# A change to a kernel

A Trainium2 kernel in raw Bass. Each change is traced through the code before it is run; then its result is given, and at the end why.

## The inputs

From the reference program:

~~~python
D_MODEL = 1024
BATCH = 1
SEQ = 256
DEPTH = 4
N_MIXERS = 3
N_A = (DEPTH + 2) // 3
N_B = (DEPTH + 1) // 3
N_C = DEPTH // 3
EPS = 1e-6
GM_CHUNK = 128
GM_GROUPS = 8
GM_INNER = 2 * D_MODEL
GM_GROUP_DIM = GM_INNER // GM_GROUPS
MLA_HEADS = 8
MLA_Q_RANK = D_MODEL // 4
MLA_KV_RANK = D_MODEL // 8
MLA_NOPE = 128
MLA_ROPE = 64
MLA_V = 128
ROPE_THETA = 10000.0
ATTN_BLOCK = 128
HG_HEADS = 8
HG_DK = 128
HG_DV = D_MODEL // HG_HEADS
HG_CHUNK = 64
FF_DIM = 2816
CONV_W = 3
DEPTH_2 = 2
D_MIX = D_MODEL
GROUP_DIM = 64
W_A = D_MIX // 4
W_SSD = D_MIX // 2
W_CONF = D_MIX - W_A - W_SSD
A_CONV = 3
SSD_HEAD_DIM = 64
SSD_HEADS = W_SSD // SSD_HEAD_DIM
SSD_GROUPS = 2
SSD_STATE = 128
SSD_CONV = 4
SSD_CHUNK = 128
SSD_XBC = W_SSD + 2 * SSD_GROUPS * SSD_STATE
CONF_KERNEL = 31
IN_COLS = 3 * W_A + W_SSD + SSD_XBC + SSD_HEADS + 2 * W_CONF
D_FF = ((8 * D_MODEL // 3 + 127) // 128) * 128
N_EXPERTS = 8
TOP_K = 2
D_FF_EXPERT = 7 * D_MODEL // 2
MOE_BLOCK = 128
EPS_2 = 1e-5
def setup_inputs(seed=0):
    out = dict(first_inputs(seed))
    for name, value in second_inputs(seed + 1).items():
        if name != "x":
            out[name + "_2"] = value
    return out
def setup_inputs(seed=0):
    import zlib
    import numpy as np
    out = dict(_drawn_inputs(seed))
    spreads = {}
    factors = {'conf_ln_g_2': 3.507,
     'conf_ln_b_2': 4.223,
     'norm_final_2': 8.125,
     'mla_q_norm_g': 3.006,
     'ssd_norm_w_2': 3.172,
     'norm_ffn_2': 2.934}
    for name, (base, spread) in spreads.items():
        noise = np.random.default_rng([zlib.crc32(name.encode()), seed]).standard_normal(out[name].shape)
        drawn = base * np.exp(spread * noise) if base else spread * noise
        out[name] = __import__('jax').numpy.asarray(drawn.astype(out[name].dtype))
    for name, factor in factors.items():
        out[name] = (out[name] * factor).astype(out[name].dtype)
    return out
~~~

## The kernel

This version passes the check below. Parts that the changes do not touch are left out, as marked.

~~~python
from contextlib import ExitStack
import concourse.bass as bass
from concourse import mybir
import numpy as np
F32 = mybir.dt.float32
I32 = mybir.dt.int32
ALU = mybir.AluOpType
ACT = mybir.ActivationFunctionType
AX_X = mybir.AxisListType.X
P = 128
TOK = 256
D = 1024
KD = D // P
# ... lines 14 to 17 left out
GM_INNER, GM_GROUPS = 2048, 8
KG = GM_INNER // P
HEADS = 8
Q_RANK, KV_RANK, NOPE, ROPE = 256, 128, 128, 64
# ... lines 22 to 24 left out
SSD_HEADS, SSD_GROUPS = 8, 2
CONF_KERNEL = 31
# ... lines 27 to 50 stand in the diff
NEG = -1e30
RING = 4
# ... lines 53 to 57 left out
FIRST_PARTS = [(0, 2), (2, 4), (4, 6), (6, 7), (7, 8)]
SLABS = {
    "gm_in": (2 * GM_INNER // 256, 16), "gm_out": (8, 16),
    "mla_a": (3, 16), "mla_qb": (2, 16), "mla_kvb": (1, 16), "mla_o": (4, 16),
    "hg_in": (16, 16), "hg_o": (4, 16), "ff_up": (KF, 16), "ff_down": (16, KF // 2),
# ... lines 63 to 72 stand in the diff
    return RANK_UNITS[r] if isinstance(r, int) and r < RANKS else LOOP_UNITS
# ... lines 74 to 77 left out
        bank, held, n = {}, {}, 0
        for step in [None] + list(expert_order()) + ["end"]:
# ... lines 80 to 98 left out
        self.slots, self.units, self.part_count, self.side = slot, made, parts, n
# ... lines 100 to 120 left out
def column_layout():
    at, n = {}, 0
# ... lines 123 to 130 left out
    ]:
        at[name] = n
        n += cols
    return at, n
# ... lines 135 to 142 stand in the diff
    def __init__(self, sem):
        self.sem = sem
        self.seen = {}
        self.made = 0
    def tick(self):
        self.made += 1
        return self.sem
    def own(self, eng):
        eng.wait_ge(self.sem, self.made)
    def wait(self, eng, n=1):
        self.seen[eng] = self.seen.get(eng, 0) + n
        eng.wait_ge(self.sem, self.seen[eng])
    def now(self, eng):
        return self.seen.get(eng, 0)
    def skip(self, eng, n):
        self.seen[eng] = self.seen.get(eng, 0) + n
def build(nc, ins, out, stages=STAGES):
    order = program_order(stages)
    first_slab, n = {}, 0
    for sec in order:
        first_slab[sec] = n
        n += SLABS[sec[0]][0]
    with ExitStack() as ctx:
        def sb(name, shape, dt=F32):
            return ctx.enter_context(nc.sbuf_tensor(name, shape, dt))
        def sem(name):
            return ctx.enter_context(nc.semaphore(name))
        ring = sb("ring", [P, RING, SLAB_TILES * P])
        X = sb("X", [P, KD, TOK])
        HT = sb("HT", [P, 2 * KD, TOK])
        H, T = HT[:, 0:KD, :], HT[:, KD:2 * KD, :]
        C = sb("C", [P, 4, 2, TOK])
        A = sb("A", [P, 32, TOK])
        B = sb("B", [P, 64, TOK])
        R = sb("R", [P, TOK])
        S = sb("S", [P, 2, TOK])
        dg = sb("dg", [P, 2, P])
        UW = sb("UW", [P, KD * (TOK + 4) + 2 * GM_GROUPS * P])
# ... lines 181 to 185 left out
        vec = sb("vec", [P, NCOL])
        con = sb("con", [P, NCONST])
# ... lines 188 to 194 left out
        passes = sb("passes", [P, 7, ENTRIES + 1])
        plan_i = sb("plan_i", [P, ENTRIES + 1], I32)
        ps = [ctx.enter_context(nc.psum_tensor(f"ps{i}", [P, 512], F32)) for i in range(8)]
# ... lines 198 to 200 left out
        ones = con[:, CONST["ones"]:CONST["ones"] + P]
        fold = con[:, CONST["fold"]:CONST["fold"] + P]
        mean = con[:, CONST["mean"]:CONST["mean"] + P]
        ones_wide = con[:, CONST["ones"]:CONST["ones"] + TOK]
        def V(name, i=0, n=1):
            return vec[:, COL[name] + i:COL[name] + i + n]
# ... lines 207 to 222 left out
        slab_done = sem("slab_done")
        pe_done = Count(sem("pe_done"))
# ... lines 225 to 227 left out
        dve_step = Count(sem("dve_step"))
        act_done = Count(sem("act_done"))
# ... lines 230 to 233 left out
        sq_ready = Count(sem("sq_ready"))
# ... lines 235 to 263 left out
        g_ready = Count(sem("g_ready"))
# ... lines 265 to 270 stand in the diff
        gate_done = sem("gate_done")
        h_made = sem("h_made")
        h_turned = sem("h_turned")
        side_done = sem("side_done")
        side_taken = sem("side_taken")
        gates_put = sem("gates_put")
        put_done = sem("put_done")
        y_done = sem("y_done")
# ... lines 279 to 332 left out
        place = B[:, 20, :].rearrange("p (t c) -> p t c", t=2)
        gplace = [B[:, 21, :].rearrange("p (t c) -> p t c", t=2), dtw[:, :].rearrange("p (t c) -> p t c", t=2)]
        gplace_t = [B[:, 22, :], R[:, :]]
        y_slot = [B[:, 24:28, :].rearrange("p a c -> p (a c)"), cact[:, :]]
# ... lines 337 to 361 stand in the diff
            if isinstance(r, int):
# ... lines 363 to 368 left out
        def slots_before(r, c):
            if isinstance(r, int):
                return counts.slot[r, c]
            return r * SLOTS + (UP_SLOTS if c == "down" else sum(n for n, _ in UP_CHUNKS[:c]))
        def side_before(r):
            return r * LOOP_SIDE + (counts.side - RANKS * LOOP_SIDE)
# ... lines 375 to 380 stand in the diff
            n = SLABS[name][0]
# ... lines 382 to 384 left out
        before, total = {}, dict(freed)
# ... lines 386 to 398 left out
        slabs_before_moe = n
        @block.sync
        def _(sp):
# ... lines 402 to 407 left out
            for k in range(KD):
                sp.dma_start(B[:, 8 * k:8 * k + 8, :].rearrange("p (q a) t -> p q (a t)", q=2), first_pairs[k])\
                  .then_inc(ada_first[k], 16)
                lo, hi = FIRST_PARTS[parts]
# ... lines 412 to 416 left out
            for name, use in order:
# ... lines 418 to 426 left out
                if g0 == 0:
                    sp.dma_start(flat_c, src[RING]).then_inc(w_ready[0], 16)
                    for b in range(1, RING):
                        sp.wait_ge(slab_done, b + 1)
                        sp.dma_start(ring[:, b, 0:tiles * P], src[RING + b]).then_inc(w_ready[b], 16)
                    sp.dma_start(wsbs[:, :], ins["spatial"][:, 0, :]).then_inc(spatial_ready, 16)
                    sp.dma_start(vec[:, VEC_FIRST:NCOL], ins["vectors"][:, VEC_FIRST:NCOL]).then_inc(vec_rest, 16)
                    s = 2 * RING
                rounds = (n - s) // RING
                if rounds > 1:
                    with sp.Fori(0, rounds) as i:
                        for b in range(RING):
                            g = g0 + s + b
                            sp.wait_ge(slab_done, i * RING + (g - RING + 1))
                            sp.dma_start(ring[:, g % RING, 0:tiles * P],
                                         src[i * RING + (use * n + s + b)]).then_inc(w_ready[g % RING], 16)
                    s += rounds * RING
                if g0 == 0:
                    sp.dma_start(con[:, CONST_FIRST:NCONST], ins["constants"][:, CONST_FIRST:NCONST]).then_inc(con_rest, 16)
                    sp.dma_start(posi[:, :], ins["positions"]).then_inc(positions_ready, 16)
                for t in range(s, n):
                    g = g0 + t
# ... lines 449 to 454 stand in the diff
                for j in range(count):
                    n = first + j
# ... lines 457 to 475 stand in the diff
                e = sp.value_load(plan_i[0:1, bass.ds(r, 1)], min_val=0, max_val=EXPERTS - 1)
                for c in (0, 1, 2, 3, "down"):
                    slots(r, c, e)
            h_ready.wait(sp, h_total - KD)
            for m in range(4):
                h_ready.wait(sp, 2)
                sp.dma_start(out[:, 2 * m:2 * m + 2, :], H[:, 2 * m:2 * m + 2, :]).then_inc(out_done, 16)
            sp.wait_ge(out_done, 64)
        @block.gpsimd
        def _(pool):
            pool.wait_ge(slab_done, RING)
# ... lines 487 to 491 left out
            for i in range(DEPTH - 1):
                pool.wait_ge(slab_done, first_slab[("ff_up", i)])
# ... lines 494 to 501 left out
        def _(pe):
# ... lines 503 to 863 left out
            def hybrid(i):
# ... lines 865 to 964 left out
                for m in range(4):
# ... lines 966 to 968 left out
                    for j in range(2):
                        bank = ps[7][:, 0:TOK] if m == 3 and j else ps[m][:, j * TOK:(j + 1) * TOK]
                        for n, k in enumerate([2, 3, 4, 5, 0, 1, 6, 7]):
                            if m == 0 and j == 0:
                                if k in (2, 0):
                                    y_made.wait(pe)
# ... lines 975 to 981 stand in the diff
            def moe(_):
# ... lines 983 to 988 left out
                last.then_inc(pe_done.sem, 1)
                banks_back("moe")
                summed(5)
                def token_rows(t):
# ... lines 993 to 1008 stand in the diff
                        pe.wait_ge(moe_ready[n % BUFFERS], 16 * (n // BUFFERS + 1))
                    else:
                        pe.wait_ge(moe_ready[n % BUFFERS], r * (16 * SLOTS // BUFFERS) + 16 * (n // BUFFERS + 1))
                def bank_back(kind, which, part):
                    pe.wait_ge(side_taken, counts.needs[kind, which, part])
                def gather(r, loop=False):
                    nu = LOOP_UNITS if loop else units_of(r)
                    pe.wait_ge(put_done, r + 1)
# ... lines 1017 to 1029 left out
                def flip(b, r=None):
# ... lines 1031 to 1039 left out
                def scatter(b, r=None):
# ... lines 1041 to 1045 left out
                    for m in range(4):
# ... lines 1047 to 1055 left out
                        last.then_inc(side_done, 1)
# ... lines 1057 to 1065 left out
                def up(r, c):
                    nu, loop = units_of(r), not isinstance(r, int)
                    hg = gathered[1] if loop else gathered[tokens_of[r]]
                    slots, width = UP_CHUNKS[c]
                    per = KD // slots
                    n = sum(k for k, _ in UP_CHUNKS[:c]) if loop else counts.slot[r, c]
                    for j in range(slots):
                        slot_ready(r, n)
                        slot = slot_of[n % BUFFERS]
# ... lines 1075 to 1080 stand in the diff
                                pe.wait_ge(h_made, made_before(r, c - 1) + (u + 1))
                            elif j == 0 and not loop and counts.bank_made[r, c][u]:
# ... lines 1083 to 1097 left out
                def down(r):
                    nu, loop = units_of(r), not isinstance(r, int)
# ... lines 1100 to 1145 left out
        def _(act):
            af = nc.scalar.activation
            ends = []
            def step(ins):
                ins.then_inc(act_step.tick(), 1)
                act_step.own(act)
# ... lines 1152 to 1337 left out
            def hgrn(_):
# ... lines 1339 to 1406 left out
                for b in range(4):
                    pe_done.wait(act)
                    ins = af(B[:, 16 + 2 * b:18 + 2 * b, :].rearrange("p a t -> p (a t)"), ps[4 + b][:, :], ACT.Ln,
                             bias=eps[:, 0:1], scale=1.0 / P)
                step(ins)
                for b in range(4):
                    af(B[:, 16 + 2 * b:18 + 2 * b, :], B[:, 16 + 2 * b:18 + 2 * b, :], ACT.Exp, scale=-0.5)\
                        .then_inc(act_done.tick(), 1)
                pair_out(15, ACT.Silu, B[:, 30:32, :].rearrange("p a t -> p (a t)"))
            def hybrid(i):
                sec, g0 = ("hy_in", i), first_slab[("hy_in", i)]
                d0 = before[sec]["dve"]
                def last_taps(t, k0):
                    act.wait_ge(slab_done, g0 + t + 1)
                    for j in range(2):
                        w = COL["conv_ssd"] + (i * 8 + k0 + j) * 5
                        ins = af(B[:, 4 + k0 + j, :], ps[t % 4][:, j * TOK:(j + 1) * TOK], ACT.Identity,
                                 bias=vec[:, w + 4:w + 5], scale=vec[:, w + 3:w + 4])
                    ins.then_inc(tap_ready.tick(), 1)
                def decays(q):
# ... lines 1427 to 1433 stand in the diff
                step(af(B[:, 20, :], B[:, 20, :], ACT.Exp))
                af(small[:, 0:1], V("a_log", i), ACT.Exp)
                af(B[:, 20, :], B[:, 20, :], ACT.Ln, bias=ones[:, 0:1]).then_inc(act_done.tick(), 1)
                last_taps(2, 4)
                pe_act.wait(act)
                af(B[:, 22:24, :].rearrange("p a t -> p (a t)"), ps[4][:, :], ACT.Copy).then_inc(act_done.tick(), 1)
                last_taps(3, 6)
                act.wait_ge(free_dve, d0 + 3)
                af(B[:, 16:20, :], B[:, 8:12, :], ACT.Silu).then_inc(act_pe.tick(), 1)
# ... lines 1443 to 1449 left out
                af(B[:, 12:16, :], B[:, 4:8, :], ACT.Silu).then_inc(act_pe.tick(), 1)
# ... lines 1451 to 1455 left out
                af(small[:, 24:28], ps[4][:, 0:4], ACT.Sqrt, bias=eps[:, 1:2], scale=D / 256)\
                    .then_inc(act_done.tick(), 1)
# ... lines 1458 to 1460 left out
                af(small[:, 28:30], ps[7][:, 0:2], ACT.Sqrt, bias=eps[:, 1:2], scale=D / W_CONF)\
# ... lines 1462 to 1475 stand in the diff
                ins.then_inc(act_pe.tick(), 1)
                dve_act.wait(act)
                af(small[:, 40:42], small[:, 38:40], ACT.Exp).then_inc(act_done.tick(), 1)
                def gates(r, c):
                    nu, width = units_of(r), UP_CHUNKS[c][1]
                    for u in range(nu):
                        if u == nu - 1:
                            act.wait_ge(moe_used, slots_before(r, c) + UP_CHUNKS[c][0])
                        else:
                            act.wait_ge(up_done, parts_before(r, c) + (u + 1))
                        af(gate_buf[u][:, 0:width // 2], ps[u][:, 0:width // 2], ACT.Silu).then_inc(gate_done, 1)
                def rows(r):
                    nu, loop = units_of(r), not isinstance(r, int)
                    bank0, at = (4, 0) if loop else (y_bank[r], batch_at(r))
                    dst = y_slot[0 if loop else flip_of[batch_of[r]]]
                    act.wait_ge(moe_used, slots_before(r, "down") + DOWN_SLOTS)
                    for g in range(4):
                        for u in range(nu):
# ... lines 1494 to 1505 stand in the diff
                    for c in range(len(UP_CHUNKS)):
# ... lines 1507 to 1512 left out
        def _(dve):
            tt, ts, stt = nc.vector.tensor_tensor, nc.vector.tensor_scalar, nc.vector.scalar_tensor_tensor
            def step(ins):
                ins.then_inc(dve_step.tick(), 1)
                dve_step.own(dve)
            def wide(ap, n):
                return ap.rearrange("p (o t) -> p o t", o=1).to_broadcast([P, n, TOK])
# ... lines 1520 to 1534 stand in the diff
            def times_gain(k, n, gain):
                for t in range(k, k + n):
                    ins = ts(X[:, t, :], X[:, t, :], vec[:, gain + t:gain + t + 1], None, ALU.mult)
# ... lines 1538 to 1553 left out
            def residual(sec, per_bank, gated, nxt, between=lambda m: None, gain=None):
                g0 = first_slab[sec]
                def add(m, k, n, bank):
                    if gated:
                        for j in range(n):
                            ins = stt(out=X[:, k + j, :], in0=bank[:, j * TOK:(j + 1) * TOK],
                                      scalar=gcol[:, k + j:k + j + 1], in1=X[:, k + j, :], op0=ALU.mult, op1=ALU.add)
                    else:
# ... lines 1562 to 1575 stand in the diff
                        gather_squares(2 * m, 2, 1)
# ... lines 1577 to 1582 left out
                    half_done.wait(dve)
# ... lines 1584 to 1591 stand in the diff
                    step(gather_squares(6, 1, 1))
# ... lines 1593 to 1595 left out
                add(3, 7, 1, ps[7]).then_inc(free_dve, 1)
# ... lines 1597 to 1604 stand in the diff
                    tt(S[:, 1, :], S[:, 1, :], T[:, 6, :], ALU.add).then_inc(sq_ready.tick(), 1)
                if ahead and nxt[0] != "moe":
                    u_tiles(nxt, 7, 1)
            def first_values(sec, shifted):
                step(nc.vector.tensor_copy(R[:, :], ps[6][:, TOK:512]))
                dve.wait_ge(slab_done, first_slab[sec] + 1)
# ... lines 1611 to 1620 left out
            def norm(kind, i):
# ... lines 1622 to 1635 left out
                for k in range(KD):
                    to = T if shift is not None else H
# ... lines 1638 to 1879 left out
            def hgrn(_):
# ... lines 1881 to 1958 left out
                def finish(b):
                    act_done.wait(dve)
# ... lines 1961 to 1973 left out
            def hybrid(i):
# ... lines 1975 to 1977 left out
                def conf_taps(n):
                    for d in range(tap[0], tap[0] + n):
# ... lines 1980 to 1989 stand in the diff
                            step(ins)
# ... lines 1991 to 2003 left out
                def differences(q):
                    pe_dve.wait(dve)
                    for h in (2 * q, 2 * q + 1):
                        b = ps[5 + 2 * (h % 2)]
                        ts(hy_l[:, h, 0:TOK], b[:, 0:TOK], hy_cols[:, 2, h:h + 1], 0.0, ALU.subtract, ALU.min)
                        ins = ts(hy_l[:, h, TOK:384], b[:, P:TOK], hy_cols[:, 3, h:h + 1], 0.0, ALU.subtract, ALU.min)
# ... lines 2010 to 2016 stand in the diff
                    diagonals(dg[:, :, :], 2, small[:, 24:26]).then_inc(diag_made.tick(), 1)
# ... lines 2018 to 2028 left out
                act_done.wait(dve)
# ... lines 2030 to 2035 left out
                act_done.wait(dve)
# ... lines 2037 to 2076 left out
                act_done.wait(dve)
                step(nc.vector.reciprocal(small[:, 24:28], small[:, 24:28]))
                diagonals(mla_dg, 4, small[:, 24:28]).then_inc(dve_pe.tick(), 1)
# ... lines 2080 to 2086 stand in the diff
                pe_dve.wait(dve)
# ... lines 2088 to 2092 left out
                act_done.wait(dve)
# ... lines 2094 to 2100 left out
                for d in range(3):
# ... lines 2102 to 2117 stand in the diff
                residual(("hy_out", i), 1, False, ("moe", 1) if i else ("swiglu", 0))
            def moe(_):
                lg, eq, one, two, l2, gt = [rt[:, n, :, :] for n in range(6)]
                m1, m2, pick = small[:, 32:34], small[:, 34:36], small[:, 36:38]
                prior = con[:, CONST["prior"]:CONST["prior"] + EXPERTS]
                prior = prior.rearrange("p (o e) -> p o e", o=1).to_broadcast([P, 2, EXPERTS])
# ... lines 2124 to 2132 left out
                pe_done.wait(dve)
                step(nc.vector.tensor_copy(lg, ps[4][:, 0:16].rearrange("p (t e) -> p t e", t=2)))
# ... lines 2135 to 2141 stand in the diff
                tt(small[:, 38:40], m2, m1, ALU.subtract)
                experts = con[:, CONST["expert"]:CONST["expert"] + EXPERTS]
# ... lines 2144 to 2149 left out
                size, rank, by_rank = temp[:, 64:72], temp[:, 72:80], temp[:, 80:88]
# ... lines 2151 to 2154 left out
                def outer(row, n=EXPERTS):
                    return row.rearrange("p (o e) -> p o e", o=1).to_broadcast([P, n, row.shape[1]])
                def inner(row, n=EXPERTS):
                    return row.rearrange("p (e o) -> p e o", o=1).to_broadcast([P, row.shape[1], n])
                def ranked(lo, hi):
                    for n in range(lo, hi):
                        ins = tt(rows[:, n, :, :], pick8, outer(facts[:, n, :]), ALU.mult)
                    step(ins)
# ... lines 2163 to 2182 stand in the diff
                                 passes[:, what + t, at], ALU.is_equal, ALU.mult)
                    return ins
                def put_tokens(r):
                    put(place, 0, units_of(r), slice(TURN[r], TURN[r] + 1)).then_inc(put_done, 1)
                def take_tokens(r, half):
                    dve.wait_ge(side_done, counts.number["gather", r, half] + 1)
                    for u in range(2 * half, min(2 * half + 2, units_of(r))):
# ... lines 2190 to 2197 stand in the diff
                step(tt(small[:, 44:46], small[:, 40:42], small[:, 42:44], ALU.mult))
                tt(one, one, each(small[:, 42:44]), ALU.mult)
# ... lines 2200 to 2211 stand in the diff
                    ins = nc.vector.tensor_copy(limit[:, c:c + 1], by_rank[:, r:r + 1])
                step(ins)
                base = con[:, CONST["base"]:CONST["base"] + nm]
# ... lines 2215 to 2231 stand in the diff
                def put_gates(b):
                    dst, at = gplace[flip_of[b]], 0
# ... lines 2234 to 2239 left out
                def mult(r, c):
                    nu, half, loop = units_of(r), UP_CHUNKS[c][1] // 2, not isinstance(r, int)
                    def turn(u):
                        dve.wait_ge(h_made, made_before(r, c) + (u + 1))
                        nc.vector.transpose(hidden_t(r, 8 * c, u, half // UNIT), hidden[u][:, 0:half]).then_inc(h_turned, 1)
# ... lines 2245 to 2255 left out
                def take_gates(b, at):
                    dve.wait_ge(side_done, at + 1)
                    nc.vector.tensor_copy(gplace_t[flip_of[b]], ps[6][:, 0:TOK]).then_inc(side_taken, 1)
                def add(at, r=None):
                    dve.wait_ge(side_taken, at)
                    for m in range(4):
                        dve.wait_ge(side_done, at + (m + 1))
                        xs = X[:, 2 * m:2 * m + 2, :].rearrange("p a t -> p (a t)")
                        tt(xs, xs, ps[7 - m % 2][:, :], ALU.add).then_inc(side_taken, 1)
                        if r is not None:
# ... lines 2266 to 2272 stand in the diff
                            for half in range((units_of(which) + 1) // 2):
                                take_tokens(which, half)
# ... lines 2275 to 2291 left out
                dve.wait_ge(plan_ready, 2)
# ... lines 2293 to 2327 left out
def lay_out(v):
# ... lines 2329 to 2377 left out
    half = ROPE // 2
# ... lines 2379 to 2407 left out
    assert [(n, COL[n]) for n in vectors] == list(COL.items())
    a["vectors"] = np.concatenate(list(vectors.values()), 1)
    s, t = np.arange(P)[:, None], np.arange(P)[None, :]
    blocks = [s == t, np.ones((P, TOK)), np.full((P, P), 1.0 / D), s <= t]
# ... lines 2412 to 2415 left out
    blocks += [np.broadcast_to(EXPERTS - np.arange(EXPERTS), (P, EXPERTS))]
    blocks += [np.broadcast_to(np.arange(EXPERTS), (P, EXPERTS))]
# ... lines 2418 to 2423 stand in the diff
    a["spatial"] = np.concatenate([ws, bs], 2).transpose(1, 0, 2)
# ... lines 2425 to 2434 left out
    ins = {k: nc.dram_tensor(k, x.shape, _mybir.dt.from_np(x.dtype), kind="ExternalInput").ap()
           for k, x in arrays.items()}
# ... lines 2437 to 2441 left out
~~~

## The check

Each version is built for the chip and then run in the instruction-level simulator with its race detector on. The run must end, and the outputs must be finite and agree with the reference within bounds. A version can fail by a data race, a semaphore race, a deadlock, NaN or inf, wrong values, a read of memory that it has not written, or a refusal by the build. The simulator fills memory that was never written with NaN and refuses most reads of bytes that still belong to an earlier tile.

## Change 1, to the kernel above

~~~diff
--- before.py
+++ after.py
@@ -27,24 +27,26 @@
 EXPERTS, EF = 8, 3584
 KE = EF // P
 UNIT = 32
-RANK_UNITS = [4, 2, 2, 3, 2, 3, 2]
-TURN = [0, 6, 5, 1, 4, 2, 3, 7]
+RANK_UNITS = [2, 3, 4, 2, 2, 3, 2]
+TURN = [0, 2, 1, 6, 4, 3, 5, 7]
 RANKS = len(RANK_UNITS)
-GROUPS = [(0, 1, 2), (3, 4), (5, 6)]
-BATCHES = [(0,), (1, 2), (3,), (5,), (4, 6)]
+GROUPS = [(0, 1), (2, 3, 4), (5, 6)]
+BATCHES = [(1,), (0, 3), (2,), (5,), (4, 6)]
 LOOP_UNITS = 2
-MORE = [(0, 128), (0, 192), (1, 96), (1, 160), (1, 224), (2, 96), (2, 160), (3, 64), (4, 64), (5, 64), (6, 64)]
+MORE = [(0, 64), (0, 128), (0, 192), (1, 128), (1, 192), (2, 96), (2, 160), (2, 224), (3, 96), (3, 160), (4, 64), (5, 64),
+        (6, 64), (7, 64)]
 ENTRIES = EXPERTS + len(MORE)
+AHEAD = 1.0e6
 UP_CHUNKS = [(4, 512), (4, 512), (4, 512), (2, 256)]
 UP_SLOTS, DOWN_SLOTS = 14, 7
 SLOTS = UP_SLOTS + DOWN_SLOTS
 SLOT = 4096
 BUFFERS = 7
 SIDE = {
-    (0, 0): [("gather", 1)], (1, 0): [("gather", 2)], (1, 1): [("flip", 0)], (2, 1): [("flip", 1)],
-    (2, 3): [("gather", 3)], (3, 0): [("gather", 4)], (3, 1): [("scatter", 0)], (4, 1): [("scatter", 1)],
-    (3, 2): [("flip", 2)], (4, 3): [("gather", 5)], (5, 0): [("gather", 6)], (5, 1): [("scatter", 2)],
-    (6, 1): [("flip", 3)], (6, "down"): [("scatter", 3), ("gather", 7), ("flip", 4)],
+    (0, 0): [("gather", 1)], (0, 1): [("gather", 2)], (1, 0): [("flip", 0)], (0, 2): [("flip", 1)],
+    (0, "down"): [("gather", 3)], (1, "down"): [("gather", 4)], (2, 0): [("scatter", 0)], (3, 0): [("flip", 2)],
+    (3, 3): [("gather", 5)], (4, 3): [("gather", 6)], (4, "down"): [("scatter", 2)], (5, 0): [("scatter", 1)],
+    (6, 0): [("flip", 3)], (5, 1): [("flip", 4)], (6, "down"): [("scatter", 3), ("gather", 7)],
 }
 LAST_BATCH = len(BATCHES) - 1
 LEVELS = [128, 64, 32, 16, 8, 4, 2, 1]
@@ -63,10 +65,14 @@
     "hy_in": (11, 16), "hy_out": (4, 16), "sw_up": (KF, 16), "sw_down": (16, KF // 2),
 }
 def expert_order():
+    yield 0, 0
     for group in GROUPS:
         for c in range(len(UP_CHUNKS)):
             for r in group:
-                yield r, c
+                if r:
+                    yield r, c
+                elif c + 1 < len(UP_CHUNKS):
+                    yield r, c + 1
         for r in group:
             yield r, "down"
 def units_of(r):
@@ -135,8 +141,9 @@
 COL, NCOL = column_layout()
 CONST = {"ident": 0, "ones": P, "mean": 3 * P, "tri": 4 * P, "mask": 5 * P, "neg": 13 * P, "sel": 14 * P,
          "iota": 22 * P, "prior": 23 * P, "expert": 23 * P + 8, "base": 23 * P + 16,
-         "nth": 23 * P + 16 + len(MORE), "fold": 23 * P + 16 + 2 * len(MORE)}
-NCONST = 24 * P + 16 + 2 * len(MORE)
+         "nth": 23 * P + 16 + len(MORE), "fold": 23 * P + 16 + 2 * len(MORE),
+         "first": 24 * P + 16 + 2 * len(MORE)}
+NCONST = 24 * P + 16 + 2 * len(MORE) + EXPERTS
 CONST_FIRST = 5 * P
 VEC_FIRST = DEPTH * 48 + DEPTH * KD
 class Count:
@@ -265,6 +272,7 @@
         act_conv = sem("act_conv")
         conv_step = sem("conv_step")
         plan_ready = sem("plan_ready")
+        u_turned = sem("u_turned")
         moe_ready = [sem(f"moe_ready{b}") for b in range(BUFFERS)]
         moe_used = sem("moe_used")
         up_done = sem("up_done")
@@ -337,25 +345,25 @@
         flat_c = C[:, :, :, :].rearrange("p a b t -> p (a b t)")
         flat_a = A[:, :, :].rearrange("p a t -> p (a t)")
         ring_flat = ring[:, :, :].rearrange("p a t -> p (a t)")
-        slot_of = [ring_flat[:, 0:SLOT], ring_flat[:, SLOT:2 * SLOT],
-                   B[:, 32:48, :].rearrange("p a t -> p (a t)"), B[:, 48:64, :].rearrange("p a t -> p (a t)"),
-                   flat_a[:, KE * P:KE * P + SLOT], HT[:, :, :].rearrange("p a t -> p (a t)"), UW[:, 0:SLOT]]
+        slot_of = [flat_a[:, KE * P:KE * P + SLOT], HT[:, :, :].rearrange("p a t -> p (a t)"),
+                   B[:, 48:64, :].rearrange("p a t -> p (a t)"), B[:, 32:48, :].rearrange("p a t -> p (a t)"),
+                   ring_flat[:, SLOT:2 * SLOT], ring_flat[:, 0:SLOT], UW[:, 0:SLOT]]
         squared = [B[:, 4 + 2 * m:6 + 2 * m, :] if m < 2 else B[:, 24 + 2 * m:26 + 2 * m, :] for m in range(4)]
         gate_buf = [flat_c[:, u * TOK:(u + 1) * TOK] for u in range(4)]
         hidden = [flat_c[:, 4 * TOK + u * TOK:4 * TOK + (u + 1) * TOK] for u in range(4)]
         counts = ExpertCounts()
         assert counts.slots == RANKS * SLOTS
         LOOP_SIDE = 6
-        tokens_of = [0, 1, 2, 0, 1, 0, 1, 1]
-        y_bank = [4, 3, 4, 4, 3, 4, 3]
-        y_bank_free = [0, 0, 1, 3, 2, 4, 5]
+        tokens_of = [2, 0, 1, 2, 0, 1, 2, 1]
+        y_bank = [3, 4, 4, 3, 4, 4, 3]
+        y_bank_free = [0, 0, 2, 1, 3, 5, 4]
         spare = [B[:, 4:8, :].rearrange("p a c -> p (a c)"), B[:, 28:32, :].rearrange("p a c -> p (a c)"),
                  con[:, CONST["mask"]:CONST["mask"] + 8 * P], con[:, CONST["sel"]:CONST["sel"] + 8 * P]]
         base_spots = [flat_a[:, u * KE * UNIT:(u + 1) * KE * UNIT] for u in range(4)]
-        spots_of = [base_spots, spare[0:2], spare[2:4], base_spots[0:3], [base_spots[3], spare[0]], base_spots[0:3],
+        spots_of = [base_spots[0:2], base_spots[2:4] + spare[0:1], base_spots, spare[0:2], spare[2:4], base_spots[0:3],
                     [base_spots[3], spare[0]]]
         batch_of = {r: b for b, rounds in enumerate(BATCHES) for r in rounds}
-        flip_of = [0, 1, 0, 0, 1]
+        flip_of = [0, 1, 0, 1, 0]
         def batch_at(r):
             return sum(RANK_UNITS[q] for q in BATCHES[batch_of[r]] if q < r)
         def made_before(r, c):
@@ -375,6 +383,7 @@
         def hidden_t(r, f, u, n=1):
             spot = (spots_of[r] if isinstance(r, int) else base_spots)[u]
             return spot[:, f * UNIT:(f + n) * UNIT]
+        squares_c = C[:, :, :, :].rearrange("p a b t -> p (a b) t")
         h_total = KD * sum(kind not in ("ada", "final_1", "moe") for kind, _ in stages)
         block = ctx.enter_context(nc.Block())
         def bank_uses(name):
@@ -449,6 +458,8 @@
                     sp.wait_ge(slab_done, g - RING + 1)
                     sp.dma_start(ring[:, g % RING, 0:tiles * P], src[use * n + t])\
                       .then_inc(w_ready[g % RING], 16)
+            last_out = first_slab[("hy_out", 1)]
+            assert last_out % RING == 2
             def slots(r, c, e):
                 at = slots_before(r, c)
                 first, count = (UP_SLOTS, DOWN_SLOTS) if c == "down" else (sum(n for n, _ in UP_CHUNKS[:c]), UP_CHUNKS[c][0])
@@ -457,19 +468,25 @@
                     b = (at + j) % BUFFERS if isinstance(r, int) else n % BUFFERS
                     if not isinstance(r, int) or at + j >= BUFFERS:
                         sp.wait_ge(moe_used, at + (j - BUFFERS + 1))
-                    elif at + j == BUFFERS - 2:
-                        sp.wait_ge(plan_ready, 2)
-                        sp.wait_ge(side_done, 1)
+                    elif at + j == 3:
+                        sp.wait_ge(slab_done, last_out + 1)
+                    elif at + j == 4:
+                        sp.wait_ge(slab_done, last_out + 2)
+                    elif at + j == 5:
+                        sp.wait_ge(slab_done, slabs_before_moe)
+                    elif at + j == 6:
+                        sp.wait_ge(u_turned, 2)
                     src = ins["w_moe_up"][e * UP_SLOTS + n] if n < UP_SLOTS else \
                         ins["w_moe_down"][e * DOWN_SLOTS + (n - UP_SLOTS)]
                     sp.dma_start(slot_of[b], src).then_inc(moe_ready[b], 16)
-            sp.wait_ge(slab_done, slabs_before_moe)
-            sp.wait_ge(plan_ready, 1)
-            for group in GROUPS:
-                chosen = {r: sp.value_load(plan_i[0:1, TURN[r]:TURN[r] + 1], min_val=0, max_val=EXPERTS - 1) for r in group}
-                for r, c in expert_order():
-                    if r in group:
-                        slots(r, c, chosen[r])
+            chosen = {0: 0}
+            for r, c in expert_order():
+                if r not in chosen:
+                    sp.wait_ge(plan_ready, 1)
+                    for q in next(group for group in GROUPS if r in group):
+                        if q:
+                            chosen[q] = sp.value_load(plan_i[0:1, TURN[q]:TURN[q] + 1], min_val=0, max_val=EXPERTS - 1)
+                slots(r, c, chosen[r])
             sp.wait_ge(plan_ready, 2)
             end = sp.value_load(plan_i[0:1, ENTRIES:ENTRIES + 1], min_val=EXPERTS, max_val=ENTRIES)
             with sp.Fori(RANKS, end) as r:
@@ -975,7 +992,7 @@
                                 elif k == 6:
                                     act_pe.wait(pe)
                             last = mm(bank, ring[:, (g0 + m) % RING, k * 256 + j * P:k * 256 + j * P + P],
-                                      B[:, 56 + k, :], start=(n == 0), stop=(n == KD - 1))
+                                      B[:, 24 + k, :], start=(n == 0), stop=(n == KD - 1))
                         if m == 3 and j == 0:
                             last.then_inc(half_done.sem, 1)
                     last.then_inc(slab_done, 1)
@@ -993,16 +1010,16 @@
                     for k in range(KD):
                         last = nc.tensor.transpose(ps[2 * t + k // 4][:, (k % 4) * P:(k % 4 + 1) * P],
                                                    U[:, k, t * P:(t + 1) * P], ident)
-                    last.then_inc(pe_done.sem, 1)
+                    last.then_inc(u_turned, 1)
                 token_rows(0)
+                token_rows(1)
                 dve_pe.wait(pe)
-                chosen = [T[:, 0, t * EXPERTS:(t + 1) * EXPERTS] for t in range(2)]
-                mm(ps[6][:, 16:24], ones, chosen[0], start=True, stop=False)
-                mm(ps[6][:, 16:24], ones, chosen[1], start=False, stop=True).then_inc(pe_done.sem, 1)
+                chosen = [flat_c[:, t * EXPERTS:(t + 1) * EXPERTS] for t in range(2)]
                 mm(ps[7][:, 0:8], tri, chosen[0], start=True, stop=True)
                 mm(ps[7][:, 8:16], ones, chosen[0], start=True, stop=False)
                 mm(ps[7][:, 8:16], tri, chosen[1], start=False, stop=True).then_inc(pe_done.sem, 1)
-                token_rows(1)
+                mm(ps[4][:, 16:24], ones, chosen[0], start=True, stop=False)
+                mm(ps[4][:, 16:24], ones, chosen[1], start=False, stop=True).then_inc(pe_done.sem, 1)
                 act_pe.wait(pe)
                 def slot_ready(r, n):
                     if isinstance(r, int):
@@ -1075,6 +1092,8 @@
                         for u in range(nu):
                             if not loop and c == 0 and j == 0 and u % 2 == 0:
                                 pe.wait_ge(side_taken, counts.number["gather", r, u // 2] + 1)
+                            if not loop and (r, c, j, u) == (2, 0, 0, 3):
+                                pe.wait_ge(y_done, 4)
                             if j == 0 and loop and c == 0 and u == 0:
                                 pe.wait_ge(h_made, made_before(r, 0))
                             elif j == 0 and loop and c:
@@ -1427,7 +1446,7 @@
                     diff_made.wait(act)
                     af(hy_l[:, 2 * q:2 * q + 2, :], hy_l[:, 2 * q:2 * q + 2, :], ACT.Exp).then_inc(act_done.tick(), 1)
                 y0_made.wait(act)
-                af(A[:, 20:22, :].rearrange("p a t -> p (a t)"), first, ACT.Sigmoid).then_inc(act_done.tick(), 1)
+                af(A[:, 0:2, :].rearrange("p a t -> p (a t)"), first, ACT.Sigmoid).then_inc(act_done.tick(), 1)
                 pe_act.wait(act)
                 af(T[:, 2, :], ps[4][:, 0:TOK], ACT.Copy).then_inc(act_pe.tick(), 1)
                 dve_act.wait(act)
@@ -1462,14 +1481,13 @@
                     .then_inc(act_done.tick(), 1)
                 dve_act.wait(act)
                 for k in range(2):
-                    ins = af(B[:, 62 + k, :], A[:, 2 + k, :], ACT.Silu, bias=V("conf_ln_b", i * 2 + k),
+                    ins = af(B[:, 30 + k, :], A[:, 2 + k, :], ACT.Silu, bias=V("conf_ln_b", i * 2 + k),
                              scale=V("conf_ln_g", i * 2 + k))
                 ins.then_inc(act_pe.tick(), 1)
             def moe(_):
                 dve_act.wait(act)
-                pe_done.skip(act, 1)
                 for t in range(2):
-                    pe_done.wait(act, 3 if t else 1)
+                    act.wait_ge(u_turned, t + 1)
                     for n in (2 * t, 2 * t + 1):
                         ins = af(B[:, 8 + 2 * n:10 + 2 * n, :].rearrange("p a t -> p (a t)"), ps[n][:, :], ACT.Identity,
                                  scale=small[:, 24 + t:25 + t])
@@ -1494,12 +1512,12 @@
                             ins = af(dst[(at + u) * UNIT:(at + u + 1) * UNIT, g * TOK:(g + 1) * TOK],
                                      ps[bank0 + u // 2][g * UNIT:(g + 1) * UNIT, (u % 2) * TOK:(u % 2 + 1) * TOK], ACT.Copy)
                         ins.then_inc(y_done, 1)
+                act.wait_ge(plan_ready, 2)
                 for r, c in expert_order():
                     if c == "down":
                         rows(r)
                     else:
                         gates(r, c)
-                act.wait_ge(plan_ready, 2)
                 end = act.value_load(plan_i[0:1, ENTRIES:ENTRIES + 1], min_val=EXPERTS, max_val=ENTRIES)
                 ends.append(end)
                 with act.Fori(RANKS, end) as r:
@@ -1520,15 +1538,15 @@
             def diagonals(dst, n, cols):
                 each = cols.rearrange("p (n o) -> p n o", o=1).to_broadcast([P, n, P])
                 return tt(dst, ident.rearrange("p (o c) -> p o c", o=1).to_broadcast([P, n, P]), each, ALU.mult)
-            def square(k, n=2):
+            def square(k, n=2, to=T):
                 xs = X[:, k:k + n, :]
-                return tt(T[:, k:k + n, :], xs, xs, ALU.mult)
-            def gather_squares(k, n, half=0):
+                return tt(to[:, k:k + n, :], xs, xs, ALU.mult)
+            def gather_squares(k, n, half=0, to=T):
                 for t in range(k, k + n):
                     if t == 0:
                         continue
-                    first = T[:, 0, :] if t == 1 else S[:, half, :]
-                    ins = tt(S[:, half, :], first, T[:, t, :], ALU.add)
+                    first = to[:, 0, :] if t == 1 else S[:, half, :]
+                    ins = tt(S[:, half, :], first, to[:, t, :], ALU.add)
                     if t < 6:
                         step(ins)
                 return ins
@@ -1562,14 +1580,15 @@
                         xs = X[:, k:k + n, :].rearrange("p a t -> p (a t)")
                         ins = tt(xs, xs, bank[:, 0:n * TOK], ALU.add)
                     return ins
+                to = squares_c if nxt[0] == "moe" else T
                 ahead = nxt[0] in ("final_1", "moe") or early(*nxt)
                 for m in range(3):
                     between(m)
                     dve.wait_ge(slab_done, g0 + per_bank * (m + 1))
                     add(m, 2 * m, 2, ps[m] if per_bank == 1 else ps[4 + m % 2]).then_inc(free_dve, 1)
                     dve.wait_ge(free_dve, before[sec]["dve"] + m + 1)
-                    step(square(2 * m))
-                    gather_squares(2 * m, 2)
+                    step(square(2 * m, to=to))
+                    gather_squares(2 * m, 2, to=to)
                     if gain is not None:
                         step(times_gain(2 * m, 2, gain))
                         step(square(2 * m))
@@ -1584,8 +1603,8 @@
                 else:
                     dve.wait_ge(slab_done, g0 + 3 * per_bank + per_bank // 2)
                 step(add(3, 6, 1, ps[3] if per_bank == 1 else ps[5]))
-                step(square(6, 1))
-                gather_squares(6, 1)
+                step(square(6, 1, to))
+                gather_squares(6, 1, to=to)
                 if gain is not None:
                     step(times_gain(6, 1, gain))
                     step(square(6, 1))
@@ -1597,8 +1616,8 @@
                 dve.wait_ge(free_dve, before[sec]["dve"] + 4)
                 if nxt[0] == "moe":
                     u_tiles(nxt, 7, 1)
-                step(square(7, 1))
-                gather_squares(7, 1).then_inc(sq_ready.tick(), 1)
+                step(square(7, 1, to))
+                gather_squares(7, 1, to=to).then_inc(sq_ready.tick(), 1)
                 if gain is not None:
                     step(times_gain(7, 1, gain))
                     step(tt(T[:, 6, :], X[:, 7, :], X[:, 7, :], ALU.mult))
@@ -1980,10 +1999,10 @@
                         for k in range(2):
                             c = COL["conf_conv"] + (i * 2 + k) * 32 + CONF_KERNEL - 1 - d
                             if d == 0:
-                                ins = ts(A[:, 2 + k, :], A[:, 18 + k, :], vec[:, c:c + 1], vec[:, c + 1:c + 2],
+                                ins = ts(A[:, 2 + k, :], A[:, 8 + k, :], vec[:, c:c + 1], vec[:, c + 1:c + 2],
                                          ALU.mult, ALU.add)
                             else:
-                                ins = stt(out=A[:, 2 + k, d:TOK], in0=A[:, 18 + k, 0:TOK - d],
+                                ins = stt(out=A[:, 2 + k, d:TOK], in0=A[:, 8 + k, 0:TOK - d],
                                           scalar=vec[:, c:c + 1], in1=A[:, 2 + k, d:TOK],
                                           op0=ALU.mult, op1=ALU.add)
                         if d < CONF_KERNEL - 1:
@@ -2010,7 +2029,7 @@
                     ins.then_inc(diff_made.tick(), 1)
                 act_done.wait(dve)
                 dve.wait_ge(slab_done, g0 + 2)
-                tt(A[:, 18:20, :].rearrange("p a t -> p (a t)"), A[:, 20:22, :].rearrange("p a t -> p (a t)"), ps[1][:, :],
+                tt(A[:, 8:10, :].rearrange("p a t -> p (a t)"), A[:, 0:2, :].rearrange("p a t -> p (a t)"), ps[1][:, :],
                    ALU.mult).then_inc(free_dve, 1)
                 dve.wait_ge(free_dve, d0 + 1)
                 if i == 0:
@@ -2080,7 +2099,7 @@
                 conf_taps(CONF_KERNEL - tap[0]).then_inc(dve_pe.tick(), 1)
                 pe_dve.wait(dve)
                 for q in range(4):
-                    ins = stt(out=B[:, 58 + q, :], in0=B[:, 44 + q, :], scalar=V("ssd_norm", i * 4 + q),
+                    ins = stt(out=B[:, 26 + q, :], in0=B[:, 44 + q, :], scalar=V("ssd_norm", i * 4 + q),
                               in1=ps[6][:, (q // 2) * TOK:(q // 2 + 1) * TOK], op0=ALU.mult, op1=ALU.mult)
                 ins.then_inc(y_made.tick(), 1)
                 dve_pe.own(dve)
@@ -2102,16 +2121,16 @@
                     for k in range(2):
                         c = COL["conv_a"] + (i * 2 + k) * 3 + 2 - d
                         if d == 0:
-                            ins = ts(A[:, 14 + k, :], A[:, 12 + k, :], vec[:, c:c + 1], None, ALU.mult)
+                            ins = ts(A[:, 6 + k, :], A[:, 12 + k, :], vec[:, c:c + 1], None, ALU.mult)
                         else:
-                            ins = stt(out=A[:, 14 + k, d:TOK], in0=A[:, 12 + k, 0:TOK - d], scalar=vec[:, c:c + 1],
-                                      in1=A[:, 14 + k, d:TOK], op0=ALU.mult, op1=ALU.add)
+                            ins = stt(out=A[:, 6 + k, d:TOK], in0=A[:, 12 + k, 0:TOK - d], scalar=vec[:, c:c + 1],
+                                      in1=A[:, 6 + k, d:TOK], op0=ALU.mult, op1=ALU.add)
                     step(ins)
                 pe_dve.wait(dve)
                 tt(A[:, 2:4, :], A[:, 2:4, :], wide(ps[5][:, TOK:512], 2), ALU.mult).then_inc(dve_act.tick(), 1)
                 dve.wait_ge(slab_done, g0 + 11)
                 for k in range(2):
-                    ins = tt(B[:, 56 + k, :], A[:, 14 + k, :], ps[2][:, k * TOK:(k + 1) * TOK], ALU.mult)
+                    ins = tt(B[:, 24 + k, :], A[:, 6 + k, :], ps[2][:, k * TOK:(k + 1) * TOK], ALU.mult)
                     if k == 0:
                         ins.then_inc(free_dve, 1)
                 ins.then_inc(y_made.tick(), 1)
@@ -2135,7 +2154,7 @@
                 best(one, lg, m1)
                 step(stt(out=l2, in0=one, scalar=NEG, in1=lg, op0=ALU.mult, op1=ALU.add))
                 best(two, l2, m2)
-                temp = T[:, :, :].rearrange("p a t -> p (a t)")
+                temp = flat_c
                 facts = temp[:, 0:56].rearrange("p (n e) -> p n e", e=EXPERTS)
                 chosen, place_no, gate = facts[:, 0:2, :], facts[:, 2:4, :], facts[:, 4:6, :]
                 tt(chosen, one, two, ALU.add).then_inc(dve_pe.tick(), 1)
@@ -2163,20 +2182,24 @@
                     for n in range(lo, hi):
                         ins = nc.vector.tensor_reduce(passes[:, n, 0:EXPERTS], rows[:, n, :, :], AX_X, ALU.add)
                     step(ins)
-                pe_done.wait(dve, 2)
-                step(nc.vector.tensor_copy(size, ps[6][:, 16:24]))
+                iota = con[:, CONST["iota"]:CONST["iota"] + P]
+                pe_done.wait(dve)
+                step(ts(place_no, ps[7][:, 0:16].rearrange("p (t e) -> p t e", t=2), 1.0, None, ALU.subtract))
+                for t in range(2):
+                    ins = ts(place[:, t, 0:RANK_UNITS[0] * UNIT], iota[:, 0:RANK_UNITS[0] * UNIT], place_no[:, t, 0:1],
+                             chosen[:, t, 0:1], ALU.is_equal, ALU.mult)
+                ins.then_inc(put_done, 1)
+                pe_done.wait(dve)
+                step(nc.vector.tensor_copy(size, ps[4][:, 16:24]))
                 key = temp[:, 88:96]
-                step(stt(out=key, in0=size, scalar=float(EXPERTS), in1=con[:, CONST["prior"]:CONST["prior"] + EXPERTS],
+                step(stt(out=key, in0=size, scalar=float(EXPERTS), in1=con[:, CONST["first"]:CONST["first"] + EXPERTS],
                          op0=ALU.mult, op1=ALU.add))
                 step(tt(square8, outer(key), inner(key), ALU.is_gt))
                 step(nc.vector.tensor_reduce(rank, square8, AX_X, ALU.add))
                 step(tt(pick8, outer(rank), inner(experts), ALU.is_equal))
                 ranked(6, 7)
                 nc.vector.tensor_copy(plan_i[:, 0:EXPERTS], passes[:, 6, 0:EXPERTS]).then_inc(plan_ready, 1)
-                pe_done.wait(dve)
-                step(ts(place_no, ps[7][:, 0:16].rearrange("p (t e) -> p t e", t=2), 1.0, None, ALU.subtract))
                 ranked(0, 4)
-                iota = con[:, CONST["iota"]:CONST["iota"] + P]
                 def put(dst, what, nu, at, off=0):
                     for t in range(2):
                         ins = ts(dst[:, t, off * UNIT:(off + nu) * UNIT], iota[:, 0:nu * UNIT], passes[:, 2 + t, at],
@@ -2190,8 +2213,8 @@
                         ins = nc.vector.transpose(gathered[tokens_of[r]][:, u * TOK:(u + 1) * TOK],
                                                   ps[6 + half][:, (u % 2) * TOK:(u % 2 + 1) * TOK])
                     ins.then_inc(side_taken, 1)
-                put_tokens(0)
                 take_tokens(0, 0)
+                put_tokens(1)
                 act_done.wait(dve)
                 step(ts(small[:, 42:44], small[:, 40:42], 1.0, None, ALU.add))
                 step(nc.vector.reciprocal(small[:, 42:44], small[:, 42:44]))
@@ -2200,12 +2223,10 @@
                 step(tt(two, two, each(small[:, 44:46]), ALU.mult))
                 step(tt(gate, one, two, ALU.add))
                 step(tt(sized8, pick8, outer(size), ALU.mult))
-                take_tokens(0, 1)
-                put_tokens(1)
                 ranked(4, 6)
                 nm = len(MORE)
                 cand = temp[:, 768:768 + 7 * nm].rearrange("p (n c) -> p n c", c=nm)
-                limit, live, nth = temp[:, 864:864 + nm], temp[:, 880:880 + nm], temp[:, 896:896 + nm]
+                limit, live, nth = temp[:, 866:866 + nm], temp[:, 880:880 + nm], temp[:, 894:894 + nm]
                 step(nc.vector.tensor_reduce(by_rank, sized8, AX_X, ALU.add))
                 for c, (r, _) in enumerate(MORE):
                     nc.vector.tensor_copy(cand[:, :, c:c + 1], passes[:, :, r:r + 1])
@@ -2215,17 +2236,18 @@
                 tt(cand[:, 2:4, :], cand[:, 2:4, :], outer(base, 2), ALU.subtract)
                 step(tt(live, limit, base, ALU.is_gt))
                 step(nc.vector.tensor_tensor_scan(nth, ones[:, 0:nm], live, 0.0, ALU.mult, ALU.add))
-                hot = temp[:, 1024:1024 + nm * nm].rearrange("p (j c) -> p j c", c=nm)
+                hot = temp[:, 908:908 + nm * nm].rearrange("p (j c) -> p j c", c=nm)
                 count = con[:, CONST["nth"]:CONST["nth"] + nm]
                 step(tt(hot, outer(nth, nm), inner(count, nm), ALU.is_equal))
                 step(tt(hot, hot, outer(live, nm), ALU.mult))
-                more = temp[:, 1152:1152 + 7 * nm * nm].rearrange("p (n j c) -> p n j c", j=nm, c=nm)
-                for n in range(7):
-                    ins = tt(more[:, n, :, :], hot, outer(cand[:, n, :], nm), ALU.mult)
-                step(ins)
-                for n in range(7):
-                    ins = nc.vector.tensor_reduce(passes[:, n, EXPERTS:ENTRIES], more[:, n, :, :], AX_X, ALU.add)
-                step(ins)
+                more = temp[:, 1104:1104 + 4 * nm * nm].rearrange("p (n j c) -> p n j c", j=nm, c=nm)
+                for lo, hi in ((0, 4), (4, 7)):
+                    for n in range(lo, hi):
+                        ins = tt(more[:, n - lo, :, :], hot, outer(cand[:, n, :], nm), ALU.mult)
+                    step(ins)
+                    for n in range(lo, hi):
+                        ins = nc.vector.tensor_reduce(passes[:, n, EXPERTS:ENTRIES], more[:, n - lo, :, :], AX_X, ALU.add)
+                    step(ins)
                 nc.vector.tensor_copy(plan_i[:, EXPERTS:ENTRIES], passes[:, 6, EXPERTS:ENTRIES])
                 ts(plan_i[:, ENTRIES:ENTRIES + 1], nth[:, nm - 1:nm], float(EXPERTS), None, ALU.add)\
                     .then_inc(plan_ready, 1)
@@ -2266,7 +2288,7 @@
                             dve.wait_ge(side_taken, at + (m + 1))
                             tt(squared[m], X[:, 2 * m:2 * m + 2, :], X[:, 2 * m:2 * m + 2, :], ALU.mult)\
                                 .then_inc(last_squared, 1)
-                after_flip = {0: 2, 1: 4, 2: 3}
+                after_flip = {0: 2, 1: 3, 2: 4}
                 def side(step):
                     for kind, which in SIDE.get(step, []):
                         if kind == "gather":
@@ -2418,6 +2440,7 @@
     blocks += [np.broadcast_to(np.array([b for _, b in MORE]), (P, len(MORE)))]
     blocks += [np.broadcast_to(np.arange(1, len(MORE) + 1), (P, len(MORE)))]
     blocks += [s % UNIT == t]
+    blocks += [np.broadcast_to(EXPERTS - np.arange(EXPERTS) + AHEAD * (np.arange(EXPERTS) == 0), (P, EXPERTS))]
     a["constants"] = np.concatenate([b.astype(np.float32) for b in blocks], 1)
     ws = f["gm_w_s"].transpose(0, 3, 1, 2).reshape(2, P, GM_GROUPS * P)
     bs = np.broadcast_to(f["gm_b_s"].reshape(2, 1, GM_GROUPS * P), (2, P, GM_GROUPS * P))
~~~

### Trace

1. The hunks, in order.
- Constants: RANK_UNITS, TURN, GROUPS, BATCHES, MORE (11 to 14 entries), AHEAD, SIDE.
- `expert_order` starts with (0, 0) and moves round 0 one chunk ahead.
- CONST gains "first"; a semaphore `u_turned` is added.
- `slot_of` is permuted; `tokens_of`, `y_bank`, `y_bank_free`, `spots_of`, `flip_of` and `squares_c` change.
- Sync: slots 3 to 6 get new waits, and expert 0 is fetched before the plan.
- PE: y operand B 56+k becomes B 24+k; the token rows increment `u_turned`; size goes to ps[4]; a `y_done` 4 guard is added.
- ACT: A 20:22 becomes A 0:2, B 62 becomes B 30; `plan_ready` 2 is awaited before the gates.
- DVE: squares for moe go to C; hybrid tiles move in A and B; `temp = flat_c`; round 0 is placed directly; `more` is split; `after_flip` changes.
- Host: one block is appended.

2. Scratch extents. `temp` has 4*2*256 = 2048 columns. `cand` is 768 + 7*14 = 866; `limit` ends at 880, `live` at 894, `nth` at 908; `hot` is 908 + 196 = 1104; `more` is 1104 + 4*196 = 1888. The second trip uses n - lo = 0..2. These regions are disjoint and fit.

3. Does ACT write C while DVE plans in it? `gate_buf` is flat_c 0:1024. ACT now executes `act.wait_ge(plan_ready, 2)` before the first `gates`, and the second increment sits on the last plan instruction, after the steps that consumed `more`. The wait closes the overlap.

4. Do the plan entries cover every token? Round r serves rank TURN[r]. Rank 0 has 64, extended at 64, 128 and 192. Rank 1 is round 2, 4 units = 128, extended at 128 and 192. Rank 2 is round 1, 96, then 96, 160, 224. Rank 3 is round 5, 96, then 96 and 160 (at most 170 tokens). Ranks 4, 5 and 6 are rounds 4, 6 and 3 with 64, extended at 64. Rank 7 is a loop entry with 64, plus (7, 64), against a bound of 512/7 = 73. Coverage is complete.

5. Is expert 0 really rank 0? `first` adds 1.0e6 to expert 0's key, above 8*256 + 8. The fp32 spacing near 1e6 is 0.0625, so integer keys stay distinct. The block is 8 wide at 24*P + 16 + 2*14, matching NCONST and the appended block.

6. `pe_done` counts. PE increments at logits (1), tri (2) and size (3). DVE waits one each, in that order. ACT uses `u_turned` 1 and 2 in place of its `pe_done` skip and waits. Any later `pe_done.wait(act)` in the tail stands in left-out lines.

7. PSUM at the start. Size goes to ps[4] columns 16:24, and its `start=True` follows `dve_pe.wait(pe)`, raised after DVE copied the logits from ps[4]. DVE then reads ps[7] while PE writes ps[4]: different banks. Gather 0 has two units, so one half in ps[6], matching the single `take_tokens(0, 0)`.

8. Early DMA. Slots 0..2 start after sync's last slab wait, g - 3 with g = last_out + 3, hence `slab_done` at last_out. That says hy_in's slabs are complete. Slot 0 is A 14..29: the printed late users now sit in A 0..3, 6..9, 12..13. Slot 1 is HT: the moe squares and `temp` moved to C. Slot 2 is B 48..63: y moved to B 24..31. Slot 3 is B 32..47; `B[:, 44 + q]` is read before `y_made`, which hy_out's first slab needs, and the wait is last_out + 1. The remaining hybrid users are left out.

9. Ring. A slab is 2048 columns, so slot 4 is ring buffers 2 and 3. With last_out % 4 == 2, hy_out occupies 2, 3, 0, 1. The waits last_out + 2 and `slabs_before_moe` free each pair. Slot 6 is UW, freed by `u_turned` 2 after the last U transpose.

10. Round 2 has four units and writes ps[3], where round 0's y lay. `pe.wait_ge(y_done, 4)` stands before u = 3 and ACT's `rows(0)` makes four increments. ACT gets there without round 2, so no cycle forms. Round 3's y in ps[3] comes after down(2), which needs all of round 2's hidden units. `y_bank_free` 2, 1, 3, 5, 4 matches the previous users of each bank.

11. Hidden spots. Round 1 uses spare[0] (B 4:8), and round 3 takes it after PE's down(1). Round 2 reuses all base spots after downs 0 and 1. Rounds 5 and 6 follow downs 2 and 3. PE completes matmuls in program order, as the Trainium skill's TensorE page states, so this holds.

12. Token buffers. Buffer 2 serves rounds 0, 3, 6; buffer 0 rounds 1, 4; buffer 1 rounds 2, 5, 7. Each gather stands at or after the last up of the previous user. Round 2 needs four units in `gathered[1]`, formerly two; its size is in left-out lines.

13. y slots. Batches (1), (2) and (4, 6) share y_slot[0]. Scatter 0 at (2, 0) precedes rows(2). Scatter 2 sits at (4, "down"), and `rows(4)` writes y_slot[0] after waiting only on `moe_used` through down(4). If the side work ran after down(4), nothing printed would order scatter 2's read with that write; if before, the wait covers it. The PE loop that places side work is left out, so this stays open. y_slot[1] is clean: scatter 1 at (5, 0) precedes rows(5).

14. Weighing. Scratch, coverage, counts, ring and banks close. Several points rest on unseen lines, among them the place of scatter 2 within its step and the width of `gathered[1]`. The riskiest new access is the early slot DMA into A, HT and B, closed as far as the printed lines go by the slab waits and the moved tiles. The forecast is a pass, with a data race as the main alternative.

Verdict before the run: it passes the check (chance of passing: 62 in 100).

### Result

The version passed the check. It also gave the right result on a Trainium2 chip.

## Why change 1 passed

A near version failed with a data race:

~~~text
PsumBankConflict: PSUM bank conflict (core 0): PE WRITE(ps6) and the earlier DVE READ(ps6) both use PSUM bank 6, partitions 0-31, and nothing orders them: the earlier instruction is DVE instruction #1784 and engine PE is only synchronized with DVE instructions through #1783.
Prior Instruction I-17738 : DVE TensorCopy wait:S[pe_done]>=44 out=[dt.float32@C_set+64:[[2048, 128], [1, 8]]] in=[dt.float32@ps6_set+16:[[512, 128], [1, 8]]]  update:S[dve_step]++1
[cut]
~~~

From that version to this one:

~~~diff
--- before.py
+++ after.py
@@ -1019,6 +1019,6 @@
                 mm(ps[7][:, 8:16], ones, chosen[0], start=True, stop=False)
                 mm(ps[7][:, 8:16], tri, chosen[1], start=False, stop=True).then_inc(pe_done.sem, 1)
-                mm(ps[6][:, 16:24], ones, chosen[0], start=True, stop=False)
-                mm(ps[6][:, 16:24], ones, chosen[1], start=False, stop=True).then_inc(pe_done.sem, 1)
+                mm(ps[4][:, 16:24], ones, chosen[0], start=True, stop=False)
+                mm(ps[4][:, 16:24], ones, chosen[1], start=False, stop=True).then_inc(pe_done.sem, 1)
                 act_pe.wait(pe)
                 def slot_ready(r, n):
@@ -2191,5 +2191,5 @@
                 ins.then_inc(put_done, 1)
                 pe_done.wait(dve)
-                step(nc.vector.tensor_copy(size, ps[6][:, 16:24]))
+                step(nc.vector.tensor_copy(size, ps[4][:, 16:24]))
                 key = temp[:, 88:96]
                 step(stt(out=key, in0=size, scalar=float(EXPERTS), in1=con[:, CONST["first"]:CONST["first"] + EXPERTS],
~~~

The easiest place to break is the bank that holds the expert sizes. Round 0's placement now ends in `ins.then_inc(put_done, 1)` before `step(nc.vector.tensor_copy(size, ps[4][:, 16:24]))`. PE's gather 0 passes `pe.wait_ge(put_done, r + 1)` on that placement alone, and DVE takes its result from `ps[6 + half]`, which is ps[6].

In the near version the size also lay in ps[6]. The message names the copy from ps6+16 as DVE #1784 and says that PE is synchronized only through #1783, likely the instruction that raises `put_done`. The conflicting PE write is likely gather 0. The old order placed round 0 after the size copy, so the same wait covered that read.

In this version the size is in ps[4]. Before it, the logits were copied out ahead of the `dve_pe` increment. After it, PE's first up of round 0 waits for `side_taken`, which `take_tokens(0, 0)` raises after the size copy. Round 1's y, the first expert output assigned to bank 4, comes later in PE's order.

The deciding rule comes from the message and the PSUM page: two engines on one bank and partition quadrant must be ordered, even at different columns.

The trace in hindsight. The forecast was right, but only part of the deciding risk was closed. Step 7 checked the logits before the size write in ps[4] and noted that gather 0 uses ps[6]. It did not ask which DVE reads `put_done` covers, nor who next writes ps[4]. The claim in step 14 that banks close therefore lacked that check.



Steps 6, 8, 12 and 13 left points to left-out lines: later `pe_done` waits, other hybrid users, the width of `gathered[1]`, and the place of scatter 2. The clean run shows that none of them makes this version fail the check. The chip run gave the right result, which alone does not prove that every access is ordered.

To carry over. When a semaphore increment moves ahead of a PSUM read on the same engine, check that the engine it releases does not next write the bank of that read, even at other columns. Check also what orders the next writer of any bank chosen instead.
